# A change to a kernel

A Trainium2 kernel in raw Bass. Each change is traced through the code before it is run; then its result is given, and at the end why.

## The inputs

From the reference program:

~~~python
D_MODEL = 2048
BATCH = 1
SEQ = 256
DEPTH = 1
HEAD_DIM = 128
N_HEADS_SB = (D_MODEL // HEAD_DIM) // 2
N_HEADS_DSA = (D_MODEL // HEAD_DIM) - N_HEADS_SB
SB_WIDTH = N_HEADS_SB * HEAD_DIM
DSA_WIDTH = N_HEADS_DSA * HEAD_DIM
IDX_HEADS = 16
IDX_DIM = 64
TOPK_MAX = 256
ROPE_THETA = 500000.0
ROPE_FRACTION = 4
D_FF = 5504
CONV_WIDTH = 3
Q_BLOCK = 128
EPS = 1e-6
NEG_BIG = -1e30
COL_SIZES = (
    SB_WIDTH, SB_WIDTH, SB_WIDTH,
    DSA_WIDTH, HEAD_DIM, HEAD_DIM,
    IDX_HEADS * IDX_DIM, IDX_DIM,
    IDX_HEADS,
)
IN_COLS = sum(COL_SIZES)
SPLIT_POINTS = tuple(int(v) for v in np.cumsum(COL_SIZES)[:-1])
_first_inputs = first_inputs
_narrow_inputs = first_inputs
DEPTH_2 = 2
CHUNK = 64
A_HEADS = 6
A_DIM = A_HEADS * HEAD_DIM
B_HEADS = 6
B_Q_LORA = 512
B_KV_LORA = 256
B_NOPE = 128
B_ROPE = 64
B_V = 128
B_DIM = B_HEADS * B_V
ROPE_THETA_2 = 10000.0
C_HEADS = 4
C_QK = 64
C_V = 2 * C_QK
C_DIM = C_HEADS * C_V
REL_BUCKETS = 32
REL_MAX_DIST = 128
def setup_inputs(seed=0):
    out = dict(first_inputs(seed))
    for name, value in second_inputs(seed + 1).items():
        if name != "x":
            out[name + "_2"] = value
    return out
def setup_inputs(seed=0):
    import zlib
    import numpy as np
    out = dict(_drawn_inputs(seed))
    spreads = {}
    factors = {'norm_g_2': 8.0,
     'b_forget_2': 4.833,
     'mla_q_norm_g_2': 8.0,
     'w_uq_2': 4.701,
     'mla_kv_norm_g_2': 8.0,
     'w_ukv_2': 3.452,
     'lambda_q1_2': 8.0,
     'lambda_k1_2': 8.0,
     'lambda_q2_2': 64.0,
     'lambda_k2_2': 64.0,
     'diff_subln_g_2': 8.0,
     'rel_bias_2': 2.907,
     'final_norm_g_2': 8.795}
    for name, (base, spread) in spreads.items():
        noise = np.random.default_rng([zlib.crc32(name.encode()), seed]).standard_normal(out[name].shape)
        drawn = base * np.exp(spread * noise) if base else spread * noise
        out[name] = __import__('jax').numpy.asarray(drawn.astype(out[name].dtype))
    for name, factor in factors.items():
        out[name] = (out[name] * factor).astype(out[name].dtype)
    return out
~~~

## The kernel

This version passes the check below. Parts that the changes do not touch are left out, as marked.

~~~python
from contextlib import ExitStack
import numpy as np
import concourse.bass as bass
from concourse import mybir
F32 = mybir.dt.float32
F32R = mybir.dt.float32r
I32 = mybir.dt.int32
ALU = mybir.AluOpType
ACT = mybir.ActivationFunctionType
AX = mybir.AxisListType
P = 128
T = 256
D = 2048
# ... lines 14 to 20 left out
QSB, KSB, VSB, QDS, KDS, VDS, QIX, KIX, WIX = 0, 1024, 2048, 3072, 4096, 4224, 4352, 5376, 5440
TOPK = 64
DFF = 5504
FT = DFF // P
# ... lines 25 to 33 left out
C_W = C_ROPE + 128
C_FLIP = C_W
REL = 383
# ... lines 37 to 54 left out
    for off, half in ((0, 16), (16, 8)):
# ... lines 56 to 68 left out
def build_program(nc, x, c, positions, w_ada, b_ada, norm1_g, w_in, sb_norm_g, dsa_norm_g, w_out, norm2_g,
# ... lines 70 to 72 left out
    rel_dram = nc.dram_tensor("rel_table", (4, REL), F32, kind="Internal")
# ... lines 74 to 76 left out
    with ctx:
        def sb(name, cols, dt=F32):
            return ctx.enter_context(nc.sbuf_tensor(name, [P, cols], dt))
        X = sb("X", 2 * D)
        with nc.sbuf_tensor("SPARE", [P, 4 * D], F32) as SPARE:
            pass
        HH, HLO = sb("HH", 2 * D, F32R), sb("HLO", 2 * D, F32R)
        with nc.sbuf_tensor("BELOW", [P, LATENT[0]], F32), nc.sbuf_tensor("LATHI", [P, 1536], F32R) as LATHI, \
                nc.sbuf_tensor("BETWEEN", [P, LATENT[1] - LATENT[0] - 1536], F32), \
                nc.sbuf_tensor("LATLO", [P, 1536], F32R) as LATLO:
            pass
        BIG = sb("BIG", 2 * W2)
        RAWT = sb("RAWT", RAW * 2 * GR)
        WHI, WLO = sb("WHI", HL * GR, F32R), sb("WLO", HL * GR, F32R)
        AD = sb("AD", 5 * 1024)
        WK = sb("WK", 3072)
        KX = sb("KX", 256)
        CST = sb("CST", C_W)
        PV = sb("PV", V_W)
        MODC = sb("MODC", 96)
        BADA = sb("BADA", 96)
        SM = sb("SM", 388)
        PS = ctx.enter_context(nc.psum_tensor("PS", [P, 8, 512], F32))
        sems = {}
        def S(name):
            if name not in sems:
                sems[name] = ctx.enter_context(nc.semaphore(name))
            return sems[name]
# ... lines 105 to 111 left out
        Xv = X[:, :].rearrange("p (h d) -> p h d", h=2)
        XN = BIG[:, 0:2 * D].rearrange("p (h d) -> p h d", h=2)
# ... lines 114 to 123 left out
        ST = SM[:, 128:160]
        WCOL = SM[:, 160:176]
        NMX, SUMS, RINV = SM[:, 176:180], SM[:, 180:184], SM[:, 184:188]
# ... lines 127 to 135 left out
        QR = AD[:, 2560:3328].rearrange("p (h w) -> p h w", h=2)
# ... lines 137 to 230 left out
        def hi(act, gs, reg, per_slot, j, size):
# ... lines 232 to 236 left out
            act.activation(WHI[:, (q % HL) * GR:(q % HL) * GR + size], r, ACT.Copy).then_inc(S("hi_done"), 1)
# ... lines 238 to 270 left out
        def ada_load(sp, u, kt):
# ... lines 272 to 276 left out
            if ada_head(u):
                src = wada_v[:, kt, 0:4096].rearrange("p (v n) -> p v n", v=2)[:, :, 512 * u:512 * u + 512]
                dst = ada_slot(u, kt).rearrange("p (v n) -> p v n", v=2)
            else:
                dst = ada_slot(u, kt)
                src = wada_v[:, kt, u * 1024:u * 1024 + 1024] if isinstance(u, int) else \
                    wada_v[:, kt, bass.ds(u * 1024, 1024)]
            sp.dma_start(dst, src).then_inc(head_in[t % 12] if ada_head(u) else ada_in[kt % 4], 16)
# ... lines 285 to 310 left out
        def ada_reduce(pe, u, bank=7):
# ... lines 312 to 316 left out
            mm.then_inc(S("ada_red"), 1)
# ... lines 318 to 335 left out
        def ada_columns(pe, u):
# ... lines 337 to 339 left out
            mm.then_inc(S("ada_red"), 1)
        def ada_out(dve, u, bank=7):
            dve.wait_ge(S("ada_red"), u + 1)
            if ada_head(u):
                src = PS[:, 7, T:2 * T].rearrange("p (i v j z) -> p v j i z", i=2, v=2, j=2)
# ... lines 345 to 358 left out
        def chunk_sp(sp, ph, it, par, n=None, ada=None):
            n = n or ph.n
            for s in range(ph.spc):
# ... lines 362 to 364 left out
                src = ph.w[s * 4 * P:s * 4 * P + rows, :].rearrange("(k p) n -> p k n", p=P)
                rs, sem = raw_slot(gs), raw_in[gs % RAW]
                if not ph.gates:
                    cs = it * (2 * ph.n) + par * ph.n
                    sl = slice(cs, cs + n) if isinstance(cs, int) else bass.ds(cs, n)
                    dst = rs[:, 0:(rows // P) * n].rearrange("p (k n) -> p k n", n=n)
                    sp.dma_start(dst, src[:, :, sl]).then_inc(sem, 16)
                else:
                    dst = rs[:, 0:4 * n].rearrange("p (k v n) -> p k v n", v=2, n=n // 2)
                    for v in range(2):
                        cs = it * ph.n + (par * (ph.n // 2) + v * DFF)
                        sl = slice(cs, cs + n // 2) if isinstance(cs, int) else bass.ds(cs, n // 2)
                        sp.dma_start(dst[:, :, v, :], src[:, :, sl]).then_inc(sem, 16)
# ... lines 378 to 401 left out
        def first_hooks(who, prep, lead=3):
# ... lines 403 to 405 left out
        def slot_sp(sp, pc, gs, s):
            ge(sp, S("lo_done"), 2 * (gs - 3))
            kn, o = min(4, pc.kts), 0
            src = pc.w[s * 4 * P:(s * 4 + kn) * P, :].rearrange("(k p) n -> p k n", p=P)
            dst = raw_slot(gs)[:, 0:kn * pc.n].rearrange("p (k n) -> p k n", n=pc.n)
            for c0, n in pc.cols:
                sp.dma_start(dst[:, :, o:o + n], src[:, :, c0:c0 + n]).then_inc(raw_in[gs % RAW], 16)
# ... lines 413 to 432 left out
        def first_out(act, pc, count):
            act.wait_ge(S("mm_done"), count)
            for m in range(2):
                bank, o = PS[:, 2 * (pc.cn % 2 if pc.cn > 2 else pc.cn) + m, :], 0
# ... lines 437 to 497 left out
        def piece_pe(pe, pc, after, stat=None):
            b, n = pc.cn % 2, pc.n
            hh, hl = (LATH, LATL) if pc.kts < 16 else (HHv, HLv)
            for gi in range(2 * pc.spc):
# ... lines 502 to 508 left out
                for k in range(pc.kg):
                    kt, o = pc.kt0 + gi * pc.kg + k, (q % HL) * GR + k * n
                    for t in range(pc.tt):
                        w = slice(o + t * P, o + (t + 1) * P)
                        bank, c = (t, 0) if n == 2 * P else (t // 2, t % 2 * T)
                        parts.append((bank, PS[:, 2 * b + bank, c:c + T], hh[:, kt, :], hl[:, kt, :], WHI[:, w], WLO[:, w], True))
                    o, m = o + pc.tt * P, n - pc.tt * P
                    for h in range(2 if m else 0):
                        bank, c = (1, h * m) if pc.tt else (h, 0)
                        parts.append((bank, PS[:, 2 * b + bank, c:c + m], hh[:, kt, h * P:(h + 1) * P],
# ... lines 519 to 522 left out
        def piece_out(eng, who, pc):
# ... lines 524 to 530 left out
            for m in range(2) if both else (0,) if who == "act" else (1,):
                src, dst = bank_out(pc, m)
                done = S("ev_act" if m == 0 else "ev_dve")
                if pc.kind in ("x", "gate") and pc.tt:
                    row = RROW.unsqueeze(1).broadcast_to((P, 2, T))
                    eng.tensor_tensor(dst.rearrange("p (j x) -> p j x", j=2), src.rearrange("p (j x) -> p j x", j=2),
                                      row, ALU.mult).then_inc(done, 1)
                elif pc.kind == "gate":
                    eng.activation(dst, src, ACT.Silu, scale=OSC[:, m:m + 1]).then_inc(done, 1)
                elif who == "act":
                    eng.activation(dst, src, ACT.Copy, scale=OSC[:, m:m + 1] if pc.kind == "x" else 1.0).then_inc(done, 1)
                elif pc.kind == "x":
                    eng.tensor_scalar(dst, src, OSC[:, m:m + 1], None, ALU.mult).then_inc(done, 1)
                else:
                    eng.tensor_copy(dst, src).then_inc(done, 1)
# ... lines 546 to 548 left out
        def bank_out(pc, m):
            bank = PS[:, 2 * (pc.cn % 2) + m, :]
            n = pc.n - pc.tt * P
            if pc.kind in ("x", "gate") and pc.tt:
                col, per, t = pc.dst
                return bank, tiles2(col, per, t + 2 * m, 2)
            if pc.tt == 2 and not n:
                return bank[:, 0:T].rearrange("p (h x) -> p h x", h=2), QN[:, pc.dst + m]
            if 2 * m < pc.tt:
                return bank.rearrange("p (j h x) -> p j h x", j=2, h=2), \
                    QN[:, pc.dst + 2 * m:pc.dst + 2 * m + 2] if pc.kind == "q" else tiles(B2, pc.dst + 2 * m * P, P, 2)
            dst = (QR if pc.kind == "q" else B2)[:, :, pc.rest:pc.rest + n]
            if pc.tt:
                return bank[:, 0:2 * n].rearrange("p (h n) -> p h n", h=2), dst
            return bank[:, 0:n], dst[:, m]
# ... lines 564 to 571 left out
        def block2_input(eng, who, l, first=None, second=None, beside=None, stat=None, lat_stat=None):
            for i, pc in enumerate(pieces[l]):
# ... lines 574 to 590 left out
                if who == "pe":
                    lat = pc.kts < 16 and pc.dst in (0, KVB)
# ... lines 593 to 604 left out
        def kout(eng, who, name, w, kts, src, tally, macs=None, ring=8, wait=None, beside=None, second=None,
                 early=None, order=None, ahead=()):
# ... lines 607 to 613 left out
            for i in range(2 * kts):
# ... lines 615 to 625 left out
                elif who == "act":
                    if split:
# ... lines 628 to 630 left out
                        eng.activation(HHv[:, r, :], src(kt), ACT.Copy).then_inc(S("st_hi"), 1)
                    if i not in ahead:
                        weight_hi(i)
                elif who == "dve":
                    if split:
                        eng.wait_ge(S("st_hi"), st0 + i + 1)
                        eng.tensor_tensor(HLv[:, r, :], src(kt), HHv[:, r, :].bitcast(F32), ALU.subtract)\
# ... lines 638 to 667 left out
                if early and c == 0:
                    if ahead and n == 7:
                        early(eng, n, {"act": weight_hi, "dve": weight_lo}.get(who))
                    else:
                        early(eng, n)
        def last_two(pe, q, parts):
            def terms(k, t, last):
                bank, o, lh, ll, wh, wl = parts[k][t]
# ... lines 676 to 689 left out
        def kout_add(eng, who, name, kts, c, tally, gated, gate_row=None, rows=64):
# ... lines 691 to 696 left out
            for t in range(4):
                i, n2, h = 4 * c + t, t // 2, t % 2
                col = c * 1024 + n2 * 512
                xs = Xv[:, h, col:col + 512]
# ... lines 701 to 727 left out
        def rms(eng, who, parts, widths, tally, chain=None):
# ... lines 729 to 731 left out
            s, ms, y, r, t = ST[:, 0:n], ST[:, 8:8 + n], ST[:, 16:16 + n], ST[:, 24:24 + n], STT_[:, 0:n]
            if who == "act":
                for i, (src, junk) in enumerate(parts):
                    eng.activation(junk, src, ACT.Square, accum_out=ST[:, i:i + 1]).then_inc(S("rm_sq"), 1)
# ... lines 736 to 748 left out
        def rms_x_squares(act, x0, c, junk):
            for i in range(4 * c, 4 * c + 4):
                n, h = i // 2, i % 2
                act.wait_ge(S("x_add"), x0 + i + 1)
                act.activation(junk(n, h), Xv[:, h, n * 512:(n + 1) * 512], ACT.Square,
                               accum_out=ST[:, 2 * n + h:2 * n + h + 1]).then_inc(S("rm_sq"), 1)
        def xn_junk(n, h):
            return XN[:, h, n * 512:(n + 1) * 512]
        def b1_junk(n, h):
            return B1[:, h, QSB + n * 512:QSB + (n + 1) * 512]
        def rms_x(eng, who, x0, tally, chain=None):
            sq = tally.add("rm_sq", 8)
            k = tally.add("rm")
            ms, y, r, t = ST[:, 8:10], ST[:, 16:18], ST[:, 24:26], STT_[:, 0:2]
            if who == "act":
                rms_x_squares(eng, x0, 1, xn_junk)
            elif who == "dve":
                eng.wait_ge(S("rm_sq"), sq)
                chain(eng.tensor_tensor(ST[:, 0:4], ST[:, 0:4], ST[:, 4:8], ALU.add))
                chain(eng.tensor_tensor(ST[:, 0:2], ST[:, 0:2], ST[:, 2:4], ALU.add))
                chain(eng.tensor_scalar(ms, ST[:, 0:2], 1.0 / D, EPS, ALU.mult, ALU.add))
# ... lines 770 to 775 stand in the diff
            else:
                k = rms_x(eng, who, x0, tally, chain)
# ... lines 778 to 789 stand in the diff
                    if kp < 7:
                        ge(eng, S("h_dve"), kp)
                    else:
                        eng.wait_ge(S("ada_out"), 4)
                turn_split(eng, who, kp, tally, lambda j, h: XN[:, h, (2 * kp + j) * P:(2 * kp + j + 1) * P],
# ... lines 795 to 802 stand in the diff
            x0 = 8 + 8 * l
            def go(eng, kp):
                if who == "pe":
                    eng.wait_ge(S("x_add"), x0 + 2 * (kp // 2 + 1))
                    if kp in (2, 3):
                        eng.wait_ge(S("h_dve"), tally.at("ts") - 1)
                if who == "act" and kp == 4:
                    eng.wait_ge(S("mm_done"), 2 * place[f"w_in_2{l}"][0])
                turn_split(eng, who, kp, tally, lambda j, h: Xv[:, h, (2 * kp + j) * P:(2 * kp + j + 1) * P],
                           scale, None, X_BANKS[kp], TAIL[:, 0:1024])
            return go
        def early_x(who, l, prep, add):
            at = {"pe": (2, 4, 6, 8), "dve": (4, 6, 8, 10), "act": (5, 7, 9, 11)}[who]
            def go(eng, kt):
                if who == "dve" and kt == 1:
                    add(eng)
                for kp in range(4):
                    if kt == at[kp]:
                        prep(eng, kp)
            return go
        def late_x(who, prep, add=None):
            at = {"pe": {1: (4,), 2: (5, 6), 3: (7,)}, "dve": {3: (4,), 4: (5,), 5: (6,), 6: (7,)},
                  "act": {4: (4,), 5: (5,), 6: (6,), 7: (7,)}}[who]
            hooks = {gi: (lambda e, kps=kps: [prep(e, kp) for kp in kps]) for gi, kps in at.items()}
# ... lines 827 to 833 stand in the diff
            if who == "pe":
                if bank is None:
                    ge(eng, S("h_dve"), t0 - 3)
                for j in range(2):
                    for h in range(2):
                        mm = eng.transpose(pb[:, (2 * j + h) * P:(2 * j + h + 1) * P], src(j, h), ident)
                mm.then_inc(S("h_tr"), 1)
                return
            f = (WK if ft is None else ft)[:, (t0 % 2) * 512:(t0 % 2 + 1) * 512]
            hh, hl = dst or (HH[:, kp * 512:(kp + 1) * 512], HLO[:, kp * 512:(kp + 1) * 512])
            if who == "dve":
                eng.wait_ge(S("h_tr"), t0 + 1)
                ge(eng, S("h_lo"), t0 - 1)
                for j in range(2):
                    kt = 2 * kp + j
                    op = eng.tensor_scalar(f[:, j * T:(j + 1) * T], pb[:, j * T:(j + 1) * T], scale(kt),
                                           None if bias is None else bias(kt), ALU.mult,
                                           ALU.bypass if bias is None else ALU.add)
                op.then_inc(S("h_dve"), 1)
# ... lines 853 to 859 stand in the diff
            def stats(eng):
                if who == "act" and l == 0:
                    eng.wait_ge(S("x_add"), 16)
                if who == "act" and l == 1:
                    eng.wait_ge(S("x_add"), 24)
                rms(eng, who, [(Xv[:, h, :], XN[:, h, :]) for h in range(2)], [D, D], tally, chain)
                if who == "dve":
                    chain(eng.tensor_copy(R1, ST[:, 24:26]))
            def final_norm(eng, h):
                eng.wait_ge(S("fin_in"), 16)
                eng.scalar_tensor_tensor(Xv[:, h, :], Xv[:, h, :], R1[:, h:h + 1], AD[:, 1024:1024 + D],
                                         ALU.mult, ALU.mult).then_inc(S("x_fin"), 1)
            def again(eng):
                if who == "act":
                    eng.wait_ge(S("x_fin"), 2)
                rms(eng, who, [(Xv[:, h, :], XN[:, h, :]) for h in range(2)], [D, D], tally, chain)
            def signal_scale(eng):
                op = eng.tensor_tensor(OSC, R1, ST[:, 24:26], ALU.mult) if l == 0 else eng.tensor_copy(OSC, R1)
# ... lines 878 to 884 left out
            def bias_pe(eng):
                eng.wait_ge(S("rel_in"), 32)
                eng.wait_ge(S("h_dve"), tally.at("ts"))
                for i in range(2):
                    mm = eng.matmul(PS[:, 4 + i, :], AD[:, 4096:4096 + P],
                                    AD[:, 3072 + 512 * i:3584 + 512 * i], start=True, stop=True)
                mm.then_inc(S("rel_mm"), 1)
            def bias_dve(eng):
                eng.wait_ge(S("rel_mm"), 1)
                for i in range(2):
                    op = eng.tensor_tensor(CB[:, 2 * i:2 * i + 2, :],
                                           PS[:, 4 + i, :].rearrange("p (a k) -> p a k", a=2),
                                           CST[:, C_CHNK:C_CHNK + T].unsqueeze(1).broadcast_to((P, 2, T)), ALU.add)
# ... lines 898 to 906 left out
        def turn(eng, who, jobs, tally, bank=None):
            for src, dst, nj, scale in jobs:
                m = tally.at("tr")
                tally.add("tr")
                b = 4 + m % 4 if bank is None else bank
                mine = who == ("act" if m % 2 == 0 else "dve")
                if who == "pe":
                    if bank is None:
# ... lines 915 to 918 left out
                    for j in range(nj):
                        for h in range(2):
                            mm = eng.transpose(PS[:, b, (2 * j + h) * P:(2 * j + h + 1) * P], src(j, h), ident)
                    mm.then_inc(S("tr_full"), 1)
                elif mine:
                    eng.wait_ge(S("tr_full"), m + 1)
                    pb = PS[:, b, 0:nj * T].rearrange("p (j h x) -> p j h x", j=nj, h=2)
                    if scale is None:
                        if who == "act":
                            op = eng.activation(dst, pb, ACT.Copy)
                        else:
                            op = eng.tensor_copy(dst, pb)
                    else:
                        for j in range(nj):
                            if who == "act":
                                op = eng.activation(dst[:, j], pb[:, j], ACT.Copy, scale=scale[j])
                            else:
                                op = eng.tensor_scalar(dst[:, j], pb[:, j], scale[j], None, ALU.mult)
# ... lines 937 to 950 left out
        def softmax_steps(eng, who, jobs, tally, chain=None, banks=None):
# ... lines 952 to 956 left out
            def bank(kind):
# ... lines 958 to 976 left out
            def pe_turn(i):
# ... lines 978 to 986 left out
                for z in range(3):
                    mm = eng.transpose(bank(1)[:, z * P:(z + 1) * P], PR[b][:, z * P:(z + 1) * P], ident)
                mm.then_inc(S("sm_pt"), 1)
            def pe_pv(i):
# ... lines 991 to 996 left out
                pt, o = PT[u % 2], bank(2)
# ... lines 998 to 1005 left out
            def dve_logits(i):
# ... lines 1007 to 1011 left out
                for hf in range(2):
                    eng.tensor_tensor_reduce(blk(LG[b], hf), blk(scores(job, m), hf), job["mask"](hf, b),
                                             -job["scale"], 3e38, ALU.add, ALU.min,
                                             NMX[:, 2 * b + hf:2 * b + hf + 1]).then_inc(S("sm_lg"), 1)
            def act_exp(i):
# ... lines 1017 to 1020 left out
                for hf in range(2):
                    eng.wait_ge(S("sm_lg"), 2 * m + hf + 1)
                    eng.activation(blk(PR[b], hf), blk(LG[b], hf), ACT.Exp, bias=NMX[:, 2 * b + hf:2 * b + hf + 1],
                                   scale=-1.0, accum_out=SUMS[:, 2 * b + hf:2 * b + hf + 1]).then_inc(S("sm_p"), 1)
            def act_pt(i):
# ... lines 1026 to 1031 left out
                eng.activation(PT[u % 2], bank(1)[:, 0:384], ACT.Copy).then_inc(S("sm_pt_out"), 1)
# ... lines 1033 to 1054 left out
            def dve_out(i):
# ... lines 1056 to 1059 left out
                if job["form"] == "plain":
                    eng.wait_ge(S("sm_ri"), m + 1)
                    for h in range(2):
                        op = eng.tensor_scalar(job["put"](h), bank(2)[:, h * P:(h + 1) * P], rinv(b, h), None, ALU.mult)
                else:
                    o = bank(2)[:, 0:T]
# ... lines 1066 to 1069 left out
        def rope(eng, chain, view, start, heads, pitch, off, half, cos, sin, tmp):
            def part(o):
                return view[:, :, start:start + heads * pitch].rearrange("p h (a x) -> p h a x", a=heads)[
                    :, :, :, off + o:off + o + half]
            n = 2 * heads * half
            t = [tmp[:, i * n:(i + 1) * n].rearrange("p (h a x) -> p h a x", h=2, a=heads) for i in range(4)]
            x1, x2 = part(0), part(half)
            cb = cos.unsqueeze(2).broadcast_to((P, 2, heads, half))
            sbn = sin.unsqueeze(2).broadcast_to((P, 2, heads, half))
# ... lines 1079 to 1089 left out
        CONV = PV[:, V_CB:V_CB + 8 * FT].rearrange("p (r v f) -> p r v f", r=4, v=2)
# ... lines 1091 to 1093 left out
        def up_pe(pe, it, par, nt, stat=None, after=None, ada=None):
            cn = it * 2 + par
            for s in range(up.spc):
                gs, reg = slot_of(up, it, par, s)
                for j in range(2):
# ... lines 1099 to 1104 left out
                    wt = {(k, t): slice((q % HL) * GR + (k * 2 * nt + t) * P, (q % HL) * GR + (k * 2 * nt + t + 1) * P)
# ... lines 1106 to 1123 left out
        def ffn_act_tap2(act, it, par, nt):
# ... lines 1125 to 1128 left out
            for t in range(2 * nt):
                op = act.activation(T1[:, t, :], ffn_tile(par, t), ACT.Identity, scale=ffn_w(3, t, nt),
                                    bias=ffn_w(0, t, nt))
# ... lines 1132 to 1157 left out
        GROW2 = [AD[:, 0:1024], WK[:, 2048:3072]]
# ... lines 1159 to 1161 left out
        def gate_row_out(eng, who, z):
            if who == "pe":
                eng.wait_ge(S("ada_out"), 12 if z else 6)
                if z == 0:
                    ge(eng, S("t1_out"), sum(t < GATE_PE for t in TURN_AT))
                eng.transpose(PS[0:KT, 7 - z, 0:P], MODC[:, GATE_AT[z]:GATE_AT[z] + KT], ident).then_inc(S("gr_turn"), 1)
            elif who == "act":
                eng.wait_ge(S("gr_turn"), z + 1)
                eng.activation(GTMP, PS[0:KT, 7 - z, 0:P], ACT.Copy).then_inc(S("gr_tmp"), 1)
            else:
                eng.wait_ge(S("gr_tmp"), z + 1)
                eng.dma_start(gate_dram[z].ap(), GTMP).then_inc(S("gr_dram"), 16)
                eng.wait_ge(S("gr_dram"), 16 * (z + 1))
        def gate_row_in(sp, z, c, dst):
            row = gate_dram[z].ap().rearrange("(c k) p -> c (k p)", c=2)[c:c + 1, :]
            sp.dma_start(dst, row.broadcast_to((P, 1024))).then_inc(S("gr_row"), 16)
        UPN = 22
        def run_up(eng, who, prep, stat=None):
# ... lines 1180 to 1291 left out
        def sb_exp_act(act, hp):
# ... lines 1293 to 1295 left out
            act.activation(SBE[hp], SBE[hp], ACT.Exp, scale=-1.0).then_inc(S("sb_exp"), 1)
        def sb_ln_act(act, hp):
            act.wait_ge(S("sb_exp"), hp + 1)
            act.activation(SBE[hp], SBE[hp], ACT.Ln, bias=1.0).then_inc(S("sb_l"), 1)
# ... lines 1300 to 1318 left out
        def ds_norm(eng, who, tally, chain=None):
# ... lines 1320 to 1346 left out
        SC = TAIL1[:, 2150:2534]
        MD, SCW = WK[:, 2304:2688], WK[:, 2688:3072]
# ... lines 1349 to 1353 left out
        def ix_pe(pe, gi):
            hf, heads = IXG[gi]
            ge(pe, S("ix_relu"), gi)
            for i in heads:
                bank, o, n = ix_place(hf, i)
# ... lines 1359 to 1363 left out
        def ix_act(act, gi):
            act.wait_ge(S("ix_mm"), gi + 1)
            ge(act, S("ix_used"), gi - 1)
            act.activation(RL[:, gi % 2, :].rearrange("p (a n) -> p a n", a=2), PS[:, 4:6, :], ACT.Relu,
                           scale=1.0 / 32).then_inc(S("ix_relu"), 1)
        def ix_dve(dve, gi, part, chain):
            hf, heads = IXG[gi]
            half = len(heads) // 2
# ... lines 1372 to 1374 left out
            for i in heads[part * half:(part + 1) * half]:
                bank, o, n = ix_place(hf, i)
# ... lines 1377 to 1388 left out
        def topk_step(dve, chain, k):
# ... lines 1390 to 1394 left out
            elif k <= TOPK // 8:
                src = SC if k == 1 else SCW
# ... lines 1397 to 1423 left out
        def turn1(eng, who, k):
            src, dst, nj = turn_jobs1()[k]
# ... lines 1426 to 1456 left out
        def block1_beside(eng, who, tally, chain=None):
# ... lines 1458 to 1512 left out
        def stick_breaking_rest(eng, who, tally, chain=None):
            def parts():
                return [(B1[:, h, QSB:QSB + 1024], B1[:, h, KSB:KSB + 1024]) for h in range(2)]
            def norm_turn(k):
# ... lines 1517 to 1522 left out
                elif who == ("act" if k % 2 == 0 else "dve"):
                    eng.wait_ge(S("m1_full"), k + 1)
                    pb = PS[:, 4 + k, :].rearrange("p (j h x) -> p j h x", j=2, h=2)
                    for j in range(2):
                        dst, sc = tiles(B1, KSB + 2 * k * P, P, 2)[:, j], PV[:, V_SB + 2 * k + j:V_SB + 2 * k + j + 1]
# ... lines 1528 to 1591 left out
            def go(e, i, weight=None):
                if who == "pe":
                    pe_go(i)
                else:
                    (act_go if who == "act" else dve_go)(i, weight)
# ... lines 1597 to 1604 left out
        def part(col, per, t, hf, r=slice(0, P)):
            o = col + t % per * T + hf * P
            return B2[r, t // per, o:o + P]
        def upto(col, per, t, hf, r=slice(0, P)):
            o = col + t % per * T
            return B2[r, t // per, o:o + (hf + 1) * P]
        def fox_jobs(l):
            def pre_dve(i, m):
                def go(dve, b):
                    dve.wait_ge(S("cum_in"), 16 * (l + 1))
                    for hf in range(2):
                        ck = CUMR[:, i, 0:P] if hf == 0 else CUMR[:, i, :]
                        caus = CST[:, C_CAUS + P:C_CAUS + T] if hf == 0 else CST[:, C_CAUS:C_CAUS + T]
                        op = dve.scalar_tensor_tensor(blk(MA[b], hf), ck, CUMQ[:, hf, i:i + 1], caus,
                                                      ALU.subtract, ALU.subtract, reverse1=True)
                    op.then_inc(S("fx_mask"), 1)
                    dve.wait_ge(S("fx_mask"), m + 1)
                return go
            return [dict(qk=lambda hf, i=i: [(part(AQ, 6, i, hf), upto(AQ, 6, 6 + i, hf))],
                         mask=lambda hf, b: blk(MA[b], hf), scale=1.0 / ROOT, v=lambda kb, i=i: b2(kb, AV + i * P),
# ... lines 1625 to 1628 left out
        def mla_jobs():
            def qk(i):
                r = slice(64 * (i % 2), 64 * (i % 2) + 64)
                return lambda hf: [(QN[:, i, hf, :], B2[:, 0:hf + 1, KVB + i * P:KVB + (i + 1) * P]),
                                   (QR[r, hf, (i // 2) * P:(i // 2 + 1) * P], KXv[r, 0:hf + 1, :])]
            return [dict(qk=qk(i), mask=lambda hf, b: right(CST[:, C_CHNK:C_CHNK + T], hf), scale=BSC,
                         v=lambda kb, i=i: b2(kb, KVB + 768 + i * P), put=tiles2(BCQ, 3, i), form="turned",
                         paired=True) for i in range(6)]
        def diff_jobs(l):
            jobs = []
            for i in range(4):
                for s in range(2):
                    r = slice(64 * s, 64 * s + 64)
                    job = dict(qk=lambda hf, i=i, r=r: [(part(CQ, 4, i, hf, r), upto(CQ, 4, 4 + i, hf, r))],
                               mask=lambda hf, b, i=i: right(CB[:, i, :], hf), scale=0.125,
# ... lines 1644 to 1649 left out
        def forget_step(eng, who, l):
# ... lines 1651 to 1653 left out
            def dve_in():
                eng.tensor_tensor(fx, B2[:, :, AF:AF + 6], BFG[:, 6 * l:6 * l + 6].unsqueeze(1)
                                  .broadcast_to((P, 2, 6)), ALU.add).then_inc(S("fx_in"), 1)
            def act_ln():
# ... lines 1658 to 1660 left out
                eng.activation(fa, fa, ACT.Exp, scale=-1.0).then_inc(S("fx_steps"), 1)
                eng.wait_ge(S("fx_steps"), 2 * l + 2)
                eng.activation(fa, fa, ACT.Ln, bias=1.0).then_inc(S("fx_ln"), 1)
# ... lines 1664 to 1680 left out
            def act_rows():
                eng.wait_ge(S("cum_turn"), l + 1)
                eng.activation(CTMP, PS[0:12, 6, P:T], ACT.Copy).then_inc(S("cum_tmp"), 1)
# ... lines 1684 to 1688 left out
        def cum_row_in(sp, l):
            sp.wait_ge(S("cum_st"), 32 * (l + 1))
            row = cum_dram[l].ap().rearrange("a n -> (a n)").rearrange("(o n) -> o n", o=1)
            sp.dma_start(AD[:, 3328:4864], row.broadcast_to((P, 6 * T))).then_inc(S("cum_in"), 16)
        def block2_beside(eng, who, l, tally, chain=None):
# ... lines 1694 to 1704 left out
            for part, t in (("act", 21), ("dve", 22), ("act_scale", 23), ("pe", 24)):
                if part.startswith(who):
                    at(t, lambda part=part: latent_norm(eng, part, l, tally, chain))
            for kp in range(3):
                at({"pe": 24, "dve": 27, "act": 28}[who] + kp, lambda kp=kp: latent_split(eng, who, l, kp, tally))
# ... lines 1710 to 1759 left out
        def block2_tail(eng, who, l, tally, chain=None):
            def go(e, kt):
                if who == "act" and kt == 1 or who == "dve" and kt == 2:
                    e.wait_ge(S("sm_o_out"), outputs(tally.at("sm")))
                    diff_norm(e, who, l, tally, chain)
                for k in range(2):
                    if kt == (4 if who == "pe" else 7) + k:
                        if who == "pe" and k == 0:
                            e.wait_ge(S("dn_out"), l + 1)
                        turn(e, who, [merged2_turns(l)[k]], tally, 7)
            return go
# ... lines 1771 to 1778 left out
        def merged2(kt):
            return AD[:, 1024 + kt * T:1024 + (kt + 1) * T] if isinstance(kt, int) else \
                AD[:, bass.ds(kt * T + 1024, T)]
        def ffn_src(kt):
            return BIG[:, kt * T:(kt + 1) * T] if isinstance(kt, int) else BIG[:, bass.ds(kt * T, T)]
        def merged1_src(kt):
            return merged1(kt)
        def latent_split(eng, who, l, kp, tally):
# ... lines 1787 to 1789 left out
            turn_split(eng, who, kp, tally, lambda j, h: b2(h, col(2 * kp + j)), sc, None,
                       dst=tuple(t[:, kp * 512:(kp + 1) * 512] for t in (LATHI, LATLO)))
        def latent_norm(eng, part, l, tally, chain=None):
# ... lines 1793 to 1795 left out
            if part == "act":
                evicted(eng, pieces[l][1])
            if part in ("act", "dve", "pe"):
                k = rms(eng, part, parts, [512, 512, 256, 256], tally, chain)
            if part == "act_scale":
                eng.wait_ge(S("rm_r"), tally.at("rm"))
                for h in range(2):
                    op = eng.activation(b2(h, BCQ, 512), b2(h, BCQ, 512), ACT.Copy, scale=ST[:, 24 + h:25 + h])
                op.then_inc(S("ln_act"), 1)
            elif part == "dve":
                for h in range(2):
                    op = eng.tensor_scalar(b2(h, BCKV, 256), b2(h, BCKV, 256), ST[:, 26 + h:27 + h], None, ALU.mult)
                op.then_inc(S("ln_dve"), 1)
            elif part == "pe":
                eng.wait_ge(S("ln_act"), l + 1)
                eng.wait_ge(S("ln_dve"), l + 1)
        def diff_norm(eng, who, l, tally, chain=None):
            parts = [(b2(h, CQ + i * P), WK[:, (4 * h + i) * P:(4 * h + i + 1) * P]) for h in range(2) for i in range(4)]
            rms(eng, who, parts, [P] * 8, tally, chain)
            if who == "dve":
                for h in range(2):
                    v = b2(h, CQ, 512).rearrange("p (a x) -> p a x", a=4)
                    op = eng.tensor_tensor(v, v, ST[:, 24 + 4 * h:28 + 4 * h].unsqueeze(2).broadcast_to((P, 4, P)),
# ... lines 1819 to 1828 left out
        def _(sp):
            ty = Tally()
            sp.dma_start(TR0[:, 0:16], c.rearrange("a (p k) -> p (a k)", p=P)).then_inc(S("c_in"), 16)
            for u in range(4):
                for kt in range(KT):
                    ada_load(sp, u, kt)
                    if u == 0 and kt in (1, 4):
                        h = kt // 4
                        sp.dma_start(Xv[:, h, :], x[0, h * P:(h + 1) * P, :]).then_inc(S("x_in"), 16)
                    if kt == 9 or kt in (12, 15) and u < 3:
                        head_sp(sp, 3 * u + kt // 3 - 3)
                    if u == 2 and kt == 8:
                        sp.wait_ge(S("rel_t"), 1)
                        sp.dma_start(rel_dram.ap(), WK[0:4, 1024:1024 + REL]).then_inc(S("rel_w"), 16)
            head_sp(sp, 10)
            head_sp(sp, 11)
            for m in range(4):
                ada_load(sp, *mac_of(m))
            block1_input(sp, "sp", None)
            gate_row_out(sp, "sp", 0)
            def gate1_in(sp, i):
                if i == 7:
                    sp.wait_ge(S("ds_full"), 4)
                    for half in range(2):
# ... lines 1853 to 1870 stand in the diff
            sp.wait_ge(S("st_hi"), 16 + 2 * FT + 32 + 17)
            sp.dma_start(WK[:, 0:D], final_norm_g_2.rearrange("(a n) -> a n", a=1).broadcast_to((P, D)))\
              .then_inc(S("fin_in"), 16)
            for i in range(4):
                h, o = i // 2, (i % 2) * 1024
                sp.wait_ge(S("y_done"), i + 1)
                sp.dma_start(out[0, h * P:(h + 1) * P, o:o + 1024], Xv[:, h, o:o + 1024]).then_inc(S("y_out"), 16)
            sp.wait_ge(S("y_out"), 64)
        @block.scalar
        def _(act):
            ty = Tally()
            chain = Chain(act, S("act_chain"))
            act.wait_ge(S("c_in"), 16)
            act.activation(TR0[:, 32:48], TR0[:, 0:16], ACT.Exp, scale=-1.0).then_inc(S("c_exp"), 1)
            rows = BIG[:, 2 * D:2 * D + 6 * P].rearrange("p (t x) -> p t x", t=6)
            act.dma_start(CST[:, :], table[:, 0:C_W]).then_inc(S("set_in"), 16)
            o = 0
            for vec, n in ((norm1_g[0], 16), (sb_norm_g[0], 8), (dsa_norm_g[0], 8), (norm2_g[0], 16),
                           (norm_g_2.rearrange("l n -> (l n)"), 32), (mla_q_norm_g_2.rearrange("l n -> (l n)"), 8),
                           (mla_kv_norm_g_2.rearrange("l n -> (l n)"), 4),
                           (diff_subln_g_2.rearrange("l n -> (l n)"), 2), (final_norm_g, 16)):
# ... lines 1892 to 1899 left out
            act.dma_start(rows[0:2 * FT, 1, :], conv_b[0].rearrange("(r x) -> r x", x=P)).then_inc(S("set_late"), 16)
            for i in range(3):
                act.dma_start(rows[0:2 * FT, 2 + i, :], conv_w[0, i].rearrange("(r x) -> r x", x=P))\
# ... lines 1903 to 1907 left out
            act.dma_start(WK[0:32, 2304:2304 + REL], onehot).then_inc(S("set_late"), 16)
            act.dma_start(BFG, b_forget_2.rearrange("l n -> (l n)").rearrange("(a n) -> a n", a=1)
                         .broadcast_to((P, 12))).then_inc(S("set_late"), 16)
            prep = prep_w_in("act", ty)
# ... lines 1912 to 1929 left out
            kout(act, "act", "w_out", w_out[0], 16, merged1_src, ty, order=W_OUT_ORDER, ahead=(0, 1, 8, 9),
                 early=stick_breaking_rest(act, "act", ty), wait=lambda e, kt: e.wait_ge(S("ds_turned"), (kt - 8) // 2 + 1) if kt > 7 else None,
# ... lines 1932 to 1934 left out
            run_up(act, "act", prep_turn("act", None, None, ty))
            prep = prep_x("act", 0, None, ty)
            kout(act, "act", "w_down", w_down[0], FT, ffn_src, ty,
                 wait=lambda e, kt: e.wait_ge(S("ff_out"), kt // 2 + 1), beside=early_x("act", 0, prep, None))
            for l in range(2):
# ... lines 1940 to 1943 left out
                kout(act, "act", f"w_out_2{l}", w_out_2[l], 16, merged2, ty, beside=early_x("act", 1, prep, None) if l == 0
                     else lambda e, kt: rms_x_squares(e, 24, 0, xn_junk) if kt == 8 else None,
                     early=block2_tail(act, "act", l, ty),
# ... lines 1947 to 1950 left out
        def _(dve):
# ... lines 1952 to 1966 left out
            def later_parameters():
# ... lines 1968 to 1970 left out
                dve.tensor_scalar(WK[0:4, 1024:1024 + REL], PS[0:4, 4, 0:REL], 8.0, None, ALU.mult)\
# ... lines 1972 to 1976 left out
            def angles():
# ... lines 1978 to 1987 left out
                for bits in (5, 16, 40):
                    part = float(np.float32(np.floor(two_pi * 2.0 ** bits) / 2.0 ** bits)) if bits < 40 else float(two_pi)
                    parts.append(part)
                    two_pi -= part
                for part in parts:
                    chain(dve.scalar_tensor_tensor(ang, rnd, -part, ang, ALU.mult, ALU.add))
# ... lines 1994 to 2009 left out
            prep = prep_w_in("dve", ty)
# ... lines 2011 to 2036 left out
            dve.wait_ge(S("rel_w"), 16)
# ... lines 2038 to 2044 left out
            kout(dve, "dve", "w_out", w_out[0], 16, merged1_src, ty, macs=MAC_OUT, beside=add_out, order=W_OUT_ORDER,
                 ahead=(0, 1, 8, 9), early=stick_breaking_rest(dve, "dve", ty, chain))
# ... lines 2047 to 2054 left out
            run_up(dve, "dve", prep_turn("dve", lambda kt: SCOL[:, kt:kt + 1], lambda kt: MODC[:, 48 + kt:49 + kt], ty))
            ffn_dve_gate(dve, 21, 1)
            prep = prep_x("dve", 0, lambda kt: PV[:, V_NG + kt:V_NG + kt + 1], ty)
            kout(dve, "dve", "w_down", w_down[0], FT, ffn_src, ty,
                 beside=early_x("dve", 0, prep, lambda e: kout_add(e, "dve", "w_down", FT, 0, ty, True, GROW2)))
            add = lambda e: kout_add(e, "dve", "w_down", FT, 1, ty, True, GROW2)
            for l in range(2):
# ... lines 2062 to 2066 left out
                kout(dve, "dve", f"w_out_2{l}", w_out_2[l], 16, merged2, ty, beside=early_x("dve", 1, prep, first) if l == 0
                     else lambda e, kt, first=first: first(e) if kt == 1 else None,
                     early=block2_tail(dve, "dve", l, ty, chain))
            add(dve)
            dve.wait_ge(S("x_add"), 32)
            rms_x(dve, "dve", 24, ty, chain)
            dve.wait_ge(S("fin_in"), 32)
            for i in range(4):
                h, o = i // 2, (i % 2) * 1024
                dve.scalar_tensor_tensor(Xv[:, h, o:o + 1024], Xv[:, h, o:o + 1024], ST[:, 24 + h:25 + h],
                                         WK[:, o:o + 1024], ALU.mult, ALU.mult).then_inc(S("y_done"), 1)
        @block.gpsimd
        def _(pool):
            ty = Tally()
            chain = Chain(pool, S("pool_chain"))
            pool.memset(KX[:, :], 0.0).then_inc(S("kx_zero"), 1)
            prep = prep_turn("pool", None, None, ty)
            for kp in range(8):
                prep(pool, kp)
            for z in range(2):
                kout_add(pool, "pool", "w_out", 16, z, ty, True)
            run_up(pool, "pool", prep)
            kout_add(pool, "pool", "w_down", FT, 0, ty, True)
            for l in range(2):
                prep = prep_x("pool", l, None, ty)
                for kp in range(8):
                    if kp == 4 and l == 0:
                        kout_add(pool, "pool", "w_down", FT, 1, ty, True)
                    prep(pool, kp)
                for kp in range(3):
                    latent_split(pool, "pool", l, kp, ty)
                rp = CST[:, C_ROPE:C_ROPE + P].rearrange("p (h i) -> p h i", h=2)
                evicted(pool, pieces[l][1])
                chain(rope(pool, chain, B2, BKR, 1, 64, 0, 32, rp[:, :, 0:32], rp[:, :, 32:64], WK[:, 1536:1792]))
# ... lines 2101 to 2105 left out
                pool.tensor_tensor(AD[:, 1024:2560], tiles2(AQ, 6, 0, 6), tiles2(AG, 6, 0, 6), ALU.mult).then_inc(S("gated2"), 1)
                pool.wait_ge(S("silu"), 6 * l + 6)
                pool.tensor_tensor(AD[:, 2560:4096].rearrange("p (z n) -> p z n", z=2), B2[:, :, BCQ:BCQ + 768],
                                   tiles2(AG, 6, 6, 6).rearrange("p (z n) -> p z n", z=2), ALU.mult).then_inc(S("gated2"), 1)
        @block.tensor
        def _(pe):
            ty = Tally()
            for kt in range(8):
                ada_matvec(pe, 0, kt)
            pe.wait_ge(S("set_in"), 16 * NSET)
            rows = BIG[:, 2 * D:2 * D + 6 * P].rearrange("p (t x) -> p t x", t=6)
            pe.transpose(PS[:, 6, 0:V_CB], rows[0:V_CB, 0, :], CST[0:V_CB, C_ID:C_ID + V_CB])
            pe.transpose(PS[:, 4, 384:480], rows[0:96, 5, :], CST[0:96, C_ID:C_ID + 96]).then_inc(S("par_mm"), 1)
# ... lines 2119 to 2124 stand in the diff
                pe.wait_ge(S("set_late"), 16 * NLATE)
                for i in range(4):
                    pe.transpose(PS[:, 5, 86 * i:86 * i + 86], rows[0:86, i + 1, :], CST[0:86, C_ID:C_ID + 86])
                pe.matmul(PS[0:4, 4, 0:REL], TR0[0:32, 20:24], WK[0:32, 2304:2304 + REL], start=True, stop=True)\
                  .then_inc(S("par_mm"), 1)
            prep(pe, 0)
            for kt in range(13, KT):
                ada_matvec(pe, 0, kt)
            ada_columns(pe, 0)
            for s in range(4):
                prep(pe, 2 * s + 1)
                for i in range(6):
# ... lines 2137 to 2159 left out
            kout(pe, "pe", "w_out", w_out[0], 16, None, ty, beside=reduce_8, order=W_OUT_ORDER,
                 early=stick_breaking_rest(pe, "pe", ty))
# ... lines 2162 to 2165 left out
            run_up(pe, "pe", prep_turn("pe", None, None, ty), stat=ty.at("ts"))
# ... lines 2167 to 2170 left out
            kout(pe, "pe", "w_down", w_down[0], FT, None, ty, beside=early_x("pe", 0, prep, None))
            for l in range(2):
# ... lines 2173 to 2177 left out
                kout(pe, "pe", f"w_out_2{l}", w_out_2[l], 16, None, ty, second=lambda e: turned(e, ty),
                     beside=early_x("pe", 1, prep, None) if l == 0 else None, early=block2_tail(pe, "pe", l, ty))
_NAMES = ["x", "c", "positions", "w_ada", "b_ada", "norm1_g", "w_in", "sb_norm_g", "dsa_norm_g", "w_out", "norm2_g",
          "w_up", "conv_w", "conv_b", "w_down", "final_norm_g", "norm_g_2", "w_in_2", "b_forget_2", "mla_q_norm_g_2",
          "w_uq_2", "mla_kv_norm_g_2", "w_ukv_2", "lambda_q1_2", "lambda_k1_2", "lambda_q2_2", "lambda_k2_2",
          "diff_subln_g_2", "rel_bias_2", "w_out_2", "final_norm_g_2"]
def kernel(**inputs):
# ... lines 2185 to 2187 left out
    table, onehot = constants()
    arrays = {name: np.ascontiguousarray(inputs[name]) for name in _NAMES}
    arrays["table"], arrays["onehot"] = table, onehot
    args = {name: nc.dram_tensor(name, a.shape, mybir.dt.from_np(a.dtype), kind="ExternalInput").ap()
            for name, a in arrays.items()}
    args["out"] = nc.dram_tensor("out", (1, T, D), F32, kind="ExternalOutput").ap()
# ... lines 2194 to 2196 left out
~~~

## The check

Each version is built for the chip and then run in the instruction-level simulator with its race detector on. The run must end, and the outputs must be finite and agree with the reference within bounds. A version can fail by a data race, a semaphore race, a deadlock, NaN or inf, wrong values, a read of memory that it has not written, or a refusal by the build. The simulator fills memory that was never written with NaN and refuses most reads of bytes that still belong to an earlier tile. The race detector takes semaphore waits and drains, with what follows from them, as order. Queue order serves between TensorE's matmuls and transposes, except in the row-tile case below; on another engine it does not order a compute instruction's write after an earlier compute instruction's read, whatever the distance. It also counts as data races, when nothing orders them, two engines on one PSUM bank and 32-partition quadrant, reads included; two matmuls from different row tiles of one tiling mode into one bank and quadrant; and two Pool instructions in which different Q7 cores both read or both write the same 16 partitions, the cores being counted from each operand's start partition. A wait on an engine's compute instruction covers its earlier compute instructions. Most reads of SBUF or PSUM bytes last written under another tensor's name are refused, padding included.

## Change 1, to the kernel above

~~~diff
--- before.py
+++ after.py
@@ -770,6 +770,7 @@
                 rsqrt(eng, r, y, t, ms, chain)
                 eng.wait_ge(S("rm_r"), k)
             return k
+        XN_PARTS = (slice(0, 512), slice(512, D))
         def prep_norm(eng, who, tally, chain=None, x0=None):
             if x0 is None:
                 k = rms(eng, who, [(Xv[:, h, :], XN[:, h, :]) for h in range(2)], [D, D], tally, chain)
@@ -778,12 +779,18 @@
             n = tally.add("xn")
             if who == "act":
                 eng.wait_ge(S("rm_r"), k)
-                eng.activation(XN[:, 0, :], Xv[:, 0, :], ACT.Copy, scale=ST[:, 24:25]).then_inc(S("xn_act"), 1)
+                for part in XN_PARTS:
+                    eng.activation(XN[:, 0, part], Xv[:, 0, part], ACT.Copy, scale=ST[:, 24:25]).then_inc(S("xn_act"), 1)
             elif who == "dve":
-                eng.tensor_scalar(XN[:, 1, :], Xv[:, 1, :], ST[:, 25:26], None, ALU.mult).then_inc(S("xn_dve"), 1)
+                for part in XN_PARTS:
+                    eng.tensor_scalar(XN[:, 1, part], Xv[:, 1, part], ST[:, 25:26], None, ALU.mult)\
+                       .then_inc(S("xn_dve"), 1)
             elif who == "pe":
-                eng.wait_ge(S("xn_act"), n)
-                eng.wait_ge(S("xn_dve"), n)
+                eng.wait_ge(S("xn_act"), 2 * n - 1)
+                eng.wait_ge(S("xn_dve"), 2 * n - 1)
+        def xn_rest(pe, n):
+            pe.wait_ge(S("xn_act"), 2 * n)
+            pe.wait_ge(S("xn_dve"), 2 * n)
         def prep_w_in(who, tally):
             def go(eng, kp):
                 if who == "pe":
@@ -795,8 +802,12 @@
                            lambda kt: SCOL[:, kt:kt + 1], lambda kt: MODC[:, kt:kt + 1], 6 if kp < 7 else 7)
             return go
         def prep_turn(who, scale, bias, tally):
-            return lambda eng, kp: turn_split(eng, who, kp, tally, lambda j, h: XN[:, h, (2 * kp + j) * P:
-                                                                                  (2 * kp + j + 1) * P], scale, bias)
+            def go(eng, kp):
+                if who == "pe" and kp == 2:
+                    xn_rest(eng, 2)
+                turn_split(eng, who, kp, tally, lambda j, h: XN[:, h, (2 * kp + j) * P:(2 * kp + j + 1) * P], scale, bias,
+                           low="dve" if kp == 0 else "pool")
+            return go
         X_BANKS = [0, 1, 0, 1, 4, 5, 6, 7]
         assert all(place[f"w_in_2{l}"][1] % 2 == 1 for l in range(2))
         def prep_x(who, l, scale, tally):
@@ -827,7 +838,7 @@
             if who == "dve":
                 hooks[2] = add
             return hooks
-        def turn_split(eng, who, kp, tally, src, scale, bias, bank=None, ft=None, dst=None):
+        def turn_split(eng, who, kp, tally, src, scale, bias, bank=None, ft=None, dst=None, low="pool"):
             t0 = tally.at("ts")
             tally.add("ts")
             pb = PS[:, 4 + t0 % 4 if bank is None else bank, :]
@@ -853,7 +864,7 @@
             elif who == "act":
                 eng.wait_ge(S("h_dve"), t0 + 1)
                 eng.activation(hh, f, ACT.Copy).then_inc(S("h_act"), 1)
-            elif who == "pool":
+            if who == low:
                 eng.wait_ge(S("h_act"), t0 + 1)
                 eng.tensor_tensor(hl, f, hh.bitcast(F32), ALU.subtract).then_inc(S("h_lo"), 1)
         def input_norm(who, l, tally, chain=None):
@@ -1853,18 +1864,21 @@
                         gate_row_in(sp, 0, half, GROW1[half])
             kout(sp, "sp", "w_out", w_out[0], 16, None, ty, macs=MAC_OUT, order=W_OUT_ORDER, early=gate1_in)
             run_up(sp, "sp", None)
-            sp.wait_ge(S("ada_red"), 12)
-            gate_row_out(sp, "sp", 1)
-            for half in range(2):
-                gate_row_in(sp, 1, half, GROW2[half])
-            sp.wait_ge(S("rel_w"), 16)
-            sp.dma_start(AD[:, 1024:1024 + D], final_norm_g.rearrange("(a n) -> a n", a=1).broadcast_to((P, D)))\
-              .then_inc(S("fin_in"), 16)
-            ra = rel_dram.ap()
-            toeplitz = bass.AP(tensor=ra.tensor, offset=0, ap=[[1, P], [REL, 4], [1, T]])
-            sp.dma_start(AD[:, 3072:4096].rearrange("p (a k) -> p a k", a=4), toeplitz).then_inc(S("rel_in"), 16)
-            sp.dma_start(AD[:, 4096:4096 + P], table[:, C_FLIP:C_FLIP + P]).then_inc(S("rel_in"), 16)
-            kout(sp, "sp", "w_down", w_down[0], FT, None, ty)
+            def rows_for_block2(sp, i):
+                if i != 7:
+                    return
+                sp.wait_ge(S("ada_red"), 12)
+                gate_row_out(sp, "sp", 1)
+                for half in range(2):
+                    gate_row_in(sp, 1, half, GROW2[half])
+                sp.wait_ge(S("rel_w"), 16)
+                sp.dma_start(AD[:, 1024:1024 + D], final_norm_g.rearrange("(a n) -> a n", a=1).broadcast_to((P, D)))\
+                  .then_inc(S("fin_in"), 16)
+                ra = rel_dram.ap()
+                toeplitz = bass.AP(tensor=ra.tensor, offset=0, ap=[[1, P], [REL, 4], [1, T]])
+                sp.dma_start(AD[:, 3072:4096].rearrange("p (a k) -> p a k", a=4), toeplitz).then_inc(S("rel_in"), 16)
+                sp.dma_start(AD[:, 4096:4096 + P], table[:, C_FLIP:C_FLIP + P]).then_inc(S("rel_in"), 16)
+            kout(sp, "sp", "w_down", w_down[0], FT, None, ty, early=rows_for_block2)
             for l in range(2):
                 block2_input(sp, "sp", l)
                 kout(sp, "sp", f"w_out_2{l}", w_out_2[l], 16, None, ty)
@@ -2119,6 +2133,7 @@
             for kt in range(8, 13):
                 ada_matvec(pe, 0, kt)
             prep_norm(pe, "pe", ty)
+            xn_rest(pe, 1)
             pe.wait_ge(S("par_out"), 1)
             prep = prep_w_in("pe", ty)
             def later_parameters():
~~~

### Trace

1. Hunks in order.
 - `XN_PARTS` is new: columns 0:512 and 512:2048.
 - `prep_norm`: the ACT and DVE writes of XN are cut in two, so `xn_act` and `xn_dve` rise by 2 per norm. PE waits for 2n-1, and the new `xn_rest` waits for 2n.
 - `prep_turn`: becomes a `go` with `xn_rest(eng, 2)` for PE at kp 2, and passes `low="dve"` at kp 0, otherwise `"pool"`.
 - `turn_split`: new argument `low`, default `"pool"`. The low-part subtraction (writes `hl`, increments `h_lo`) is done by the engine whose name equals `low`.
 - SP: gate row 1, the final norm gain and the rel table loads move from before `kout(w_down)` to its `early` hook at i == 7.
 - PE: `xn_rest(pe, 1)` after the first `prep_norm`.

2. XN split, first norm (n = 1). ACT waits `rm_r` k, then writes XN[:,0,0:512] (`xn_act` 1) and XN[:,0,512:2048] (`xn_act` 2). DVE does the same for half 1. PE waits 1 and 1 in `prep_norm`, then `xn_rest(pe, 1)` waits 2 and 2 before any transpose. Each semaphore has a single incrementing engine, so the counts are unambiguous. The slices [P,512] and [P,1536] are plain fp32 SBUF operands. Closed by `xn_rest(pe, 1)`.

3. XN split, second norm (n = 2). PE waits 3 and 3. Transpose kp 0 reads columns 0:256 and kp 1 reads 256:512, both inside the first part. kp 2 reads 512:768, and `if who == "pe" and kp == 2: xn_rest(eng, 2)` waits 4 and 4 just before it. kp 7 reads 1792:2048, after the same wait. These columns match the split exactly. Any other waits on `xn_act` would be in omitted lines.

4. FFN low part at kp 0. If block 1 made 8 turns, t0 = 8. DVE waits `h_tr` 9, writes f in WK slot 0 and increments `h_dve`, then under `if who == low` waits `h_act` 9. ACT waits `h_dve` 9 only, writes `hh` and increments, so there is no cycle. DVE then subtracts f and `hh`, which are two SBUF inputs over all 128 partitions starting in one quadrant. The f read is behind a semaphore, since `h_act` 9 follows `h_dve` 9.

5. Can DVE and Pool mix increments of `h_lo` there? Pool at kp 1 (t0 = 9) waits `h_act` 10, which follows `h_dve` 10. That comes from a DVE instruction after the subtraction, and a wait on an engine's compute instruction covers its earlier compute instructions. In the FFN phase taken alone, the increments are ordered.

6. Does every caller of `turn_split` have exactly one engine matching `low`? The callers are `prep_w_in`, `prep_turn`, `prep_x` and `latent_split`. The last two pass no `low` on any engine, so Pool matches and both close.

7. `prep_w_in` is used by ACT (`prep = prep_w_in("act", ty)`), DVE (`prep_w_in("dve", ty)`) and PE (`prep_w_in("pe", ty)`). Pool is different. Its program opens with `prep = prep_turn("pool", None, None, ty)` and `for kp in range(8): prep(pool, kp)`, before `kout_add(... "w_out" ...)`. Those eight calls are Pool's share of the block 1 turns, and the same `prep` later goes to `run_up`. The diff changes neither.

8. Block 1 by hand.
 - kp 0, t0 = 0: PE transposes and `h_tr` becomes 1. DVE writes f and `h_dve` becomes 1. DVE's `low` is `"pool"` by default, so it makes no subtraction. ACT writes HH[:,0:512] and `h_act` becomes 1. Pool's `go` passes `low="dve"`, so `who == low` is false and Pool emits nothing. Nobody writes HLO[:,0:512], and `h_lo` stays 0.
 - kp 1, t0 = 1: Pool has `low="pool"`, waits `h_act` 2, writes HLO[:,512:1024], and `h_lo` becomes 1 where the former version had 2.
 - kp 2: DVE's `ge(h_lo, 1)` is met by kp 1's increment. Pool then brings `h_lo` to 2.
 - kp 7: DVE's `ge(h_lo, 6)` is met by kp 1 to 6. Pool brings `h_lo` to 7.
 After eight turns `h_lo` is 7 rather than 8, and K tiles 0 and 1 have no low part.

9. Can another increment supply the eighth? Pool's next candidate is t0 = 8, where it again skips kp 0. DVE's is the FFN kp 0 subtraction, behind `h_tr` 9. PE issues that transpose only in `run_up`, after all block 1 projections and `w_out`. So `h_lo` cannot reach 8 while PE is in the input projection.

10. What does PE do with it? The projections use both HHv and HLv. PE's loop is `for s in range(4): prep(pe, 2 * s + 1)` followed by six groups. The lines holding its `h_lo` waits are left out. The last K tiles (14, 15) depend on Pool's turn 7, whose completion was count 8, so a wait that covers them asks for 8 and is never met. At s = 0, a wait covering both turns asks for 2, while `h_lo` is 1 until PE issues `prep(pe, 2)`. If that turn comes after the wait, the stop is already there.

11. The alternative symptom: a finer wait, `h_lo` ≥ 1 for tiles 0 and 1, would be met by kp 1's increment. PE would then read HLO[:,0:512], unwritten under that name, before the stall. Which comes first depends on the omitted waits.

12. SP move. At w_down's i == 7, SP waits `ada_red` 12, then `gate_row_out` waits `gr_tmp` 2 and the rows load. These depend on PE and ACT work, whose placement is partly omitted. The destination regions AD 1024:4224 and WK 2048:3072 are unchanged, and a later load needs no new order against earlier readers. Whether the weight loads can stall on it is not reached by the run, given step 8.

13. Weighing. The XN halves and the FFN subtraction hold. The certain fault is Pool's shared `prep_turn` in block 1: it skips turn 0 while DVE's `prep_w_in` does not take it over, leaving `h_lo` one short. The likeliest first symptom is PE waiting for ever on `h_lo` in the w_in projection, with every other engine stuck behind it. A read of the unwritten HLO[:,0:512] is the runner-up. Forecast: deadlock.

Verdict before the run: it deadlocks (chance of passing: 3 in 100).

### Result

The version read memory that it had not written, or went out of bounds.

~~~text
RuntimeError: Attempt to read data for sbuf tensor HLO (id: 9) accessed memory that's uninitialized
~~~

## Trying a fix

Steps 7, 8 and 11 found this. `HLO` in the message is the low part: in block 1 Pool's `prep_turn` skips kp 0 and DVE's `prep_w_in` leaves it to Pool, so HLO[:, 0:512] stays unwritten. Pool needs `prep_w_in` there, like the other engines.

~~~diff
--- before.py
+++ after.py
@@ -2095,10 +2095,10 @@
             chain = Chain(pool, S("pool_chain"))
             pool.memset(KX[:, :], 0.0).then_inc(S("kx_zero"), 1)
-            prep = prep_turn("pool", None, None, ty)
+            prep = prep_w_in("pool", ty)
             for kp in range(8):
                 prep(pool, kp)
             for z in range(2):
                 kout_add(pool, "pool", "w_out", 16, z, ty, True)
-            run_up(pool, "pool", prep)
+            run_up(pool, "pool", prep_turn("pool", None, None, ty))
             kout_add(pool, "pool", "w_down", FT, 0, ty, True)
             for l in range(2):
~~~

Pool now makes all eight block 1 subtractions with `low` at its default, so `h_lo` reaches 8 and HLO is whole. In `run_up` Pool and DVE share `prep_turn`, and only DVE takes kp 0, bringing count 9; Pool's count 10 follows through `h_act` 10. The shared tally keeps its numbering. Remaining risks are the moved SP loads and left-out waits on `xn_act` or `h_lo`, which the early stop hid. A pass is likely. Chance of passing: 83 in 100.

The patched version passed the check.

The run confirms that Pool's missing turn 0 was the fault, and the patch cures it: Pool again writes HLO[:, 0:512] and raises `h_lo` to 8 in block 1. The change is kept whole, with DVE still taking kp 0 in the FFN. The XN halves and the moved SP loads passed with it, though no run tested them alone; the patched version was not run on a chip. `prep_x` and `latent_split` pass no `low` and need no mending.

## Why change 1 failed

The rule comes from the check: bytes must be written before they are read. Before the change the branch was `elif who == "pool":`, so Pool made the subtraction under either helper.

A plain count does not say which turn raised it, so a wait for 1 passes on turn 1's increment. The code shows a chip would be harmed: the low part of K tiles 0 and 1 would be leftover bytes, and any PE wait for all eight increments before the FFN would hang (not run).

The trace in hindsight. Steps 7 and 8 found the cause. Step 13 went wrong in ranking: it joined "The certain fault" to a PE wait "for ever on `h_lo`" as the likeliest symptom. No printed line gives PE's `h_lo` target, and step 10 supplied 2 or 8 by supposition. Step 11 held the right alternative and left the order open; step 13 demoted it to runner-up.

The printed code gave no ground to demote it. The gap lies in the first K tiles, while the shortfall of one blocks PE only at a wait for all eight, or at a wait whose missing count needs a turn that PE has not yet issued. A wait that later increments can meet lets PE reach the unwritten bytes first. Which symptom came first turned on the omitted waits.

Step 12 left open whether the moved SP loads stall. The patched version keeps that move and passes, so no fault showed there in the simulator. Step 12 left one destination out: `GROW2[0]` is `AD[:, 0:1024]`, so the moved loads write AD 0:4224 besides WK 2048:3072. The other recounted values, 7 after eight turns and `ge` targets 1 and 6, stand.

To carry over. When work moves between engines through a flag in a helper, list for each phase which helper every engine uses and check that exactly one engine does the work. If one drops out, a plain counter lets the next increment stand in for the missing one, so check the first reader of the unwritten bytes before forecasting a hang.
